# Rebalancing vector and scalar work in the recurrent phase: decay square, key-input high part, square, and the order of the residual steps

A Trainium2 kernel in raw Bass, reviewed for correctness before it was run.

## The reference

~~~python
import jax, jax.numpy as jnp
from jax import lax
import numpy as np
D_MODEL = 1024
BATCH = 1
SEQ = 2048
DEPTH = 2
DEC_BATCH = 1
DEC_SEQ = 64
PAST_LEN = 2048
CHUNK = 64
N_A_LAYERS = DEPTH // 2
N_B_LAYERS = DEPTH - N_A_LAYERS
D_RNN = D_MODEL
GATE_BLOCK = 256
N_GATE_BLOCKS = D_RNN // GATE_BLOCK
CONV_W = 4
LRU_C = 8.0
HEAD_DIM = 64
N_HEADS = D_MODEL // HEAD_DIM
N_KV = 2
GROUP = N_HEADS // N_KV
WINDOW = 128
WIN_CHUNKS = WINDOW // CHUNK
EPS = 1e-6
NEG = -1e30
kernel_name = "yoco_rglru_swa_sink_stream_step"
def _rmsnorm(x, g):
    xf = x.astype(jnp.float32)
    y = xf * lax.rsqrt(jnp.mean(xf * xf, axis=-1, keepdims=True) + EPS)
    return (y * g.astype(jnp.float32)).astype(x.dtype)
def _causal_conv(u, buf, w, b):
    t = u.shape[1]
    up = jnp.concatenate([buf.astype(u.dtype), u], axis=1)
    out = b
    for j in range(CONV_W):
        out = out + w[j] * up[:, j:j + t]
    return out, up[:, -(CONV_W - 1):]
def _block_diag(u, w, b):
    bsz, t, _ = u.shape
    ub = u.reshape(bsz, t, N_GATE_BLOCKS, GATE_BLOCK)
    return jnp.einsum('btnc,ncd->btnd', ub, w).reshape(bsz, t, D_RNN) + b
def _rglru(u, h0, w_gx, b_gx, w_ga, b_ga, lam):
    uf = u.astype(jnp.float32)
    i_t = jax.nn.sigmoid(_block_diag(u, w_gx, b_gx).astype(jnp.float32))
    r_t = jax.nn.sigmoid(_block_diag(u, w_ga, b_ga).astype(jnp.float32))
    log_a = LRU_C * r_t * jax.nn.log_sigmoid(lam.astype(jnp.float32))
    a = jnp.exp(log_a)
    mult = jnp.sqrt(-jnp.expm1(2.0 * log_a))
    bx = mult * i_t * uf
    bx = bx.at[:, 0].add(a[:, 0] * h0.astype(jnp.float32))
    def combine(l, r):
        return (l[0] * r[0], r[0] * l[1] + r[1])
    _, h = lax.associative_scan(combine, (a, bx), axis=1)
    return h, h[:, -1]
def _layer_a(x, conv_buf, h0, norm_g, w_in, cw, cb, w_gx, b_gx, w_ga, b_ga, lam, w_out):
    u = _rmsnorm(x, norm_g) @ w_in
    xb, gate = jnp.split(u, 2, axis=-1)
    xc, new_buf = _causal_conv(xb, conv_buf, cw, cb)
    h, h_last = _rglru(xc, h0, w_gx, b_gx, w_ga, b_ga, lam)
    y = (h * jax.nn.silu(gate.astype(jnp.float32))).astype(x.dtype) @ w_out
    return x + y, new_buf.astype(conv_buf.dtype), h_last.astype(h0.dtype)
def _shared_kv(x, norm_g, w_kv, k_norm):
    bsz, t, _ = x.shape
    kv = _rmsnorm(x, norm_g) @ w_kv
    k, v = jnp.split(kv, 2, axis=-1)
    k = _rmsnorm(k.reshape(bsz, t, N_KV, HEAD_DIM), k_norm)
    v = v.reshape(bsz, t, N_KV, HEAD_DIM)
    return k, v
def _sink_attention(q, k, v, sink, valid):
    s = jnp.einsum('bnqhgd,bnkhd->bnhgqk', q.astype(jnp.float32), k.astype(jnp.float32))
    s = s * (HEAD_DIM ** -0.5)
    s = jnp.where(valid[None, :, None, None, None, :], s, NEG)
    sk = sink.astype(jnp.float32).reshape(1, 1, N_KV, GROUP, 1, 1)
    m = jnp.maximum(jnp.max(s, axis=-1, keepdims=True), sk)
    p = jnp.exp(s - m)
    denom = jnp.sum(p, axis=-1, keepdims=True) + jnp.exp(sk - m)
    return jnp.einsum('bnhgqk,bnkhd->bnqhgd', p / denom, v.astype(jnp.float32))
def _band_attend(q, k, v, sink):
    bsz, s = q.shape[:2]
    nc = s // CHUNK
    qc = q.reshape(bsz, nc, CHUNK, N_KV, GROUP, HEAD_DIM)
    pad = ((0, 0), (WINDOW, 0), (0, 0), (0, 0))
    kp = jnp.pad(k, pad).reshape(bsz, nc + WIN_CHUNKS, CHUNK, N_KV, HEAD_DIM)
    vp = jnp.pad(v, pad).reshape(bsz, nc + WIN_CHUNKS, CHUNK, N_KV, HEAD_DIM)
    kb = jnp.concatenate([kp[:, j:j + nc] for j in range(WIN_CHUNKS + 1)], axis=2)
    vb = jnp.concatenate([vp[:, j:j + nc] for j in range(WIN_CHUNKS + 1)], axis=2)
    key_pos = (jnp.arange(nc)[:, None] * CHUNK
               + jnp.arange((WIN_CHUNKS + 1) * CHUNK)[None, :] - WINDOW)
    o = _sink_attention(qc, kb, vb, sink, key_pos >= 0)
    return o.reshape(bsz, s, N_HEADS * HEAD_DIM)
def _step_attend(q, k_all, v_all, sink):
    bsz, t = q.shape[:2]
    qc = q.reshape(bsz, 1, t, N_KV, GROUP, HEAD_DIM)
    valid = jnp.ones((1, k_all.shape[1]), dtype=bool)
    o = _sink_attention(qc, k_all[:, None], v_all[:, None], sink, valid)
    return o.reshape(bsz, t, N_HEADS * HEAD_DIM)
def _layer_b(x, k_att, v_att, is_prompt, norm_g, w_in, q_norm, sink, w_out):
    bsz, t, _ = x.shape
    u = _rmsnorm(x, norm_g) @ w_in
    q, gate = jnp.split(u, 2, axis=-1)
    q = _rmsnorm(q.reshape(bsz, t, N_HEADS, HEAD_DIM), q_norm)
    if is_prompt:
        o = _band_attend(q, k_att, v_att, sink)
    else:
        o = _step_attend(q, k_att, v_att, sink)
    y = (o * jax.nn.silu(gate.astype(jnp.float32))).astype(x.dtype) @ w_out
    return x + y
def _trunk(x, conv_state, h_state, k_cache, v_cache, is_prompt, params):
    (norm_a, w_in_a, conv_w, conv_b, w_gate_x, b_gate_x, w_gate_a, b_gate_a, lru_lambda,
     w_out_a, norm_kv, w_kv, k_norm, norm_b, w_in_b, q_norm, sinks, w_out_b) = params
    new_conv, new_h = [], []
    k_att = v_att = k_buf = v_buf = None
    for layer in range(DEPTH):
        if layer < N_A_LAYERS:
            i = layer
            x, cbuf, hl = _layer_a(x, conv_state[i], h_state[i], norm_a[i], w_in_a[i], conv_w[i],
                                   conv_b[i], w_gate_x[i], b_gate_x[i], w_gate_a[i], b_gate_a[i],
                                   lru_lambda[i], w_out_a[i])
            new_conv.append(cbuf)
            new_h.append(hl)
        else:
            if layer == N_A_LAYERS:
                k_new, v_new = _shared_kv(x, norm_kv, w_kv, k_norm)
                if is_prompt:
                    k_att, v_att = k_new, v_new
                else:
                    k_att = jnp.concatenate([k_cache.astype(k_new.dtype), k_new], axis=1)
                    v_att = jnp.concatenate([v_cache.astype(v_new.dtype), v_new], axis=1)
                k_buf, v_buf = k_att[:, -WINDOW:], v_att[:, -WINDOW:]
            j = layer - N_A_LAYERS
            x = _layer_b(x, k_att, v_att, is_prompt, norm_b[j], w_in_b[j], q_norm[j], sinks[j],
                         w_out_b[j])
    return x, jnp.stack(new_conv), jnp.stack(new_h), k_buf, v_buf
def setup_inputs(seed: int = 0) -> dict:
    key = jax.random.key(seed)
    ks = jax.random.split(key, 32)
    f32 = jnp.float32
    nrm = lambda k, shape, scale: jax.random.normal(k, shape, f32) * scale
    u = jax.random.uniform(ks[14], (N_A_LAYERS, D_RNN), f32, 0.9, 0.999)
    return {
        "x_prompt": nrm(ks[0], (BATCH, SEQ, D_MODEL), 1.0),
        "x_sample": nrm(ks[1], (DEC_BATCH, DEC_SEQ, D_MODEL), 1.0),
        "state_conv": nrm(ks[2], (N_A_LAYERS, DEC_BATCH, CONV_W - 1, D_RNN), 1.0),
        "state_rglru": nrm(ks[3], (N_A_LAYERS, DEC_BATCH, D_RNN), 0.5),
        "cache_k_win": nrm(ks[4], (DEC_BATCH, WINDOW, N_KV, HEAD_DIM), 1.0),
        "cache_v_win": nrm(ks[5], (DEC_BATCH, WINDOW, N_KV, HEAD_DIM), 1.0),
        "norm_a": 1.0 + nrm(ks[6], (N_A_LAYERS, D_MODEL), 0.02),
        "w_in_a": nrm(ks[7], (N_A_LAYERS, D_MODEL, 2 * D_RNN), D_MODEL ** -0.5),
        "conv_w": nrm(ks[8], (N_A_LAYERS, CONV_W, D_RNN), CONV_W ** -0.5),
        "conv_b": nrm(ks[9], (N_A_LAYERS, D_RNN), 0.02),
        "w_gate_x": nrm(ks[10], (N_A_LAYERS, N_GATE_BLOCKS, GATE_BLOCK, GATE_BLOCK), GATE_BLOCK ** -0.5),
        "b_gate_x": nrm(ks[11], (N_A_LAYERS, D_RNN), 0.02),
        "w_gate_a": nrm(ks[12], (N_A_LAYERS, N_GATE_BLOCKS, GATE_BLOCK, GATE_BLOCK), GATE_BLOCK ** -0.5),
        "b_gate_a": nrm(ks[13], (N_A_LAYERS, D_RNN), 0.02),
        "lru_lambda": jnp.log(u) - jnp.log1p(-u),
        "w_out_a": nrm(ks[15], (N_A_LAYERS, D_RNN, D_MODEL), D_RNN ** -0.5),
        "norm_kv": 1.0 + nrm(ks[16], (D_MODEL,), 0.02),
        "w_kv": nrm(ks[17], (D_MODEL, 2 * N_KV * HEAD_DIM), D_MODEL ** -0.5),
        "k_norm": 1.0 + nrm(ks[18], (HEAD_DIM,), 0.02),
        "norm_b": 1.0 + nrm(ks[19], (N_B_LAYERS, D_MODEL), 0.02),
        "w_in_b": nrm(ks[20], (N_B_LAYERS, D_MODEL, 2 * N_HEADS * HEAD_DIM), D_MODEL ** -0.5),
        "q_norm": 1.0 + nrm(ks[21], (N_B_LAYERS, HEAD_DIM), 0.02),
        "sinks": nrm(ks[22], (N_B_LAYERS, N_HEADS), 0.5),
        "w_out_b": nrm(ks[23], (N_B_LAYERS, N_HEADS * HEAD_DIM, D_MODEL), (N_HEADS * HEAD_DIM) ** -0.5),
    }
def reference(x_prompt, x_sample, state_conv, state_rglru, cache_k_win, cache_v_win,
              norm_a, w_in_a, conv_w, conv_b, w_gate_x, b_gate_x, w_gate_a, b_gate_a, lru_lambda,
              w_out_a, norm_kv, w_kv, k_norm, norm_b, w_in_b, q_norm, sinks, w_out_b):
    params = (norm_a, w_in_a, conv_w, conv_b, w_gate_x, b_gate_x, w_gate_a, b_gate_a, lru_lambda,
              w_out_a, norm_kv, w_kv, k_norm, norm_b, w_in_b, q_norm, sinks, w_out_b)
    bp = x_prompt.shape[0]
    conv0 = jnp.zeros((N_A_LAYERS, bp, CONV_W - 1, D_RNN), x_prompt.dtype)
    h0 = jnp.zeros((N_A_LAYERS, bp, D_RNN), x_prompt.dtype)
    y_prompt, conv_p, h_p, k_p, v_p = _trunk(x_prompt, conv0, h0, None, None, True, params)
    y_sample, conv_s, h_s, k_s, v_s = _trunk(x_sample, state_conv, state_rglru, cache_k_win,
                                             cache_v_win, False, params)
    return (y_prompt, y_sample, conv_p, h_p, k_p, v_p, conv_s, h_s, k_s, v_s)
_drawn_inputs = setup_inputs
def setup_inputs(seed=0):
    import zlib
    import numpy as np
    out = dict(_drawn_inputs(seed))
    spreads = {}
    factors = {'b_gate_x': 7.186,
     'b_gate_a': 8.0,
     'norm_kv': 2.853,
     'k_norm': 2.835,
     'norm_b': 8.0,
     'q_norm': 8.0,
     'sinks': 8.0}
    for name, (base, spread) in spreads.items():
        noise = np.random.default_rng([zlib.crc32(name.encode()), seed]).standard_normal(out[name].shape)
        drawn = base * np.exp(spread * noise) if base else spread * noise
        out[name] = __import__('jax').numpy.asarray(drawn.astype(out[name].dtype))
    for name, factor in factors.items():
        out[name] = (out[name] * factor).astype(out[name].dtype)
    return out
~~~

## The kernel before

This version passed the check below.

Parts that the change does not touch are left out, as marked.

~~~python
from contextlib import ExitStack
import concourse.bass as bass
from concourse import mybir
from concourse.alu_op_type import AluOpType as ALU
F32 = mybir.dt.float32
F32R = mybir.dt.float32r
ACT = mybir.ActivationFunctionType
AX = mybir.AxisListType
P = 128
D = 1024
NB = D // P
SAMPLE = 64
PROMPT = 2048
TOTAL = SAMPLE + PROMPT
WINDOW = 128
CHUNK = 64
HEAD = 64
CONV = 4
HALO = CONV - 1
EPS = 1e-6
PT = 352
PN = TOTAL // PT
RT = 264
RN = TOTAL // RT
AT = 256
AN = PROMPT // AT
NG = 4
SLOTS_A, SLOTS_B, SLOTS_C = 8, 6, 2
UNITS_IN_A, UNITS_GATE, UNITS_KV, UNITS_OUT_A = 16, 4, 2, 8
U_A1 = 0
U_GATE = U_A1 + UNITS_IN_A
U_KV = U_GATE + UNITS_GATE
U_OUT_A = U_KV + UNITS_KV
U_B1 = U_OUT_A + UNITS_OUT_A
U_OUT_B = U_B1 + 16
UNITS = U_OUT_B + 8
# ... lines 37 to 54 left out
def build(nc, A):
    stack = ExitStack()
    with stack:
        def sem(name):
            return stack.enter_context(nc.semaphore(name))
        def sems(name, n):
            return [sem(f"{name}{i}") for i in range(n)]
        def tensors(where):
            def sb(name, shape, dt=F32):
                return where.enter_context(nc.sbuf_tensor(name, shape, dt))
# ... lines 65 to 85 left out
        banks = [stack.enter_context(nc.psum_tensor(f"bank{i}", [P, 512], F32)) for i in range(4, 8)]
        s_banks = stack.enter_context(nc.psum_tensor("s_banks", [P, 4, 512], F32))
        bank = [s_banks[:, i, :] for i in range(4)] + [b[:, :] for b in banks]
        N_CONST = 3
        G_A, G_KV, G_B, B_X, B_A, LAM, CB, H0, KN, QN = range(10)
        CW = 10
# ... lines 92 to 104 left out
        w_lo_b = msb("w_lo_b", [P, SLOTS_B, D], F32R)
        def slot(k, extra=None):
            if k < SLOTS_A:
                return w_hi_a[:, k, :], w_lo_a[:, k, :]
# ... lines 109 to 283 left out
        def high_input(eng, m, s, par, blk):
# ... lines 285 to 288 left out
            nc.scalar.activation(m.hi[par][:, blk, :], m.x[:, blk % nx, :], ACT.Copy,
                                 scale=vec[:, m.gain, blk:blk + 1]).then_inc(m.x_hi, 1)
            need(eng, m.sq_added, n)
            nc.scalar.activation(m.sq[:, 0, :], m.x[:, blk % nx, :], ACT.Square).then_inc(m.sq_done, 1)
        def low_input(eng, m, s, par, blk):
            nx, n = m.x.shape[1], NB * s + blk
            eng.wait_ge(m.x_hi, n + 1)
            nc.vector.scalar_tensor_tensor(out=m.lo[par][:, blk, :], in0=m.x[:, blk % nx, :],
                                           scalar=vec[:, m.gain, blk:blk + 1], in1=m.hi[par][:, blk, :].bitcast(F32),
                                           op0=ALU.mult, op1=ALU.subtract).then_inc(m.x_lo, 1)
            eng.wait_ge(m.sq_done, n + 1)
            if blk == 0:
                need(eng, m.ms_done, s)
                nc.vector.tensor_copy(m.acc[:, 0, :], m.sq[:, 0, :]).then_inc(m.sq_added, 1)
            else:
                eng.wait_ge(m.sq_added, n)
                nc.vector.tensor_tensor(m.acc[:, 0, :], m.acc[:, 0, :], m.sq[:, 0, :], ALU.add)\
                  .then_inc(m.sq_added, 1)
        def run_project(eng, m, body):
            if m.first_weights:
# ... lines 309 to 335 left out
        def project_scalar(eng, m, after):
            def body(s, par):
                t = s - 1
                if known(s, 1, PN):
                    eng.wait_ge(m.ms_done, t + 1)
                    need(eng, m.evacuated, 2 * NB * t)
                    nc.scalar.activation(m.std[:, :], m.sum_bank[:, 0:PT], ACT.Sqrt, scale=1.0 / D,
                                         bias=eps[:, 0:1]).then_inc(m.std_done, 1)
                for j in range(2 * NB):
                    if known(s, 1, PN):
                        if m.heads and j < NB:
                            eng.wait_ge(m.evacuated, 2 * NB * t + j + 1)
                            need(eng, m.qms_done, NB * t + j - 1)
                            nc.scalar.activation(m.q2[:, j % 2, :], m.q[:, j % 4, :], ACT.Square)\
                              .then_inc(m.q2_done, 1)
                    blk = input_place(s, j)
                    if blk is not None:
                        if m.heads and blk == 0 and isinstance(s, int) and s == 1:
                            eng.wait_ge(recurrent_stored, 1)
                        high_input(eng, m, s, par, blk)
                    if known(s, 1, PN):
                        if m.heads and 2 <= j < NB + 2:
# ... lines 358 to 360 left out
                            nc.scalar.activation(m.qstd[:, :], bank[5 + q % 2][:, 0:PT], ACT.Sqrt,
                                                 scale=1.0 / HEAD, bias=eps[:, 0:1]).then_inc(m.qstd_done, 1)
                        if j >= NB:
                            eng.wait_ge(m.evacuated, 2 * NB * t + j + 1)
# ... lines 365 to 371 left out
        LW_TERMS = 8
        LW_STEPS = 5 + 2 * LW_TERMS + 4
        def decays(eng):
# ... lines 375 to 380 left out
            e, z, z2, acc, tmp = (lw[:, k, :] for k in (1, 2, 3, 4, 5))
            step(nc.vector.tensor_scalar(tmp, e, 2.0, None, ALU.add))
            step(nc.vector.reciprocal(tmp, tmp))
            step(nc.vector.tensor_tensor(z, e, tmp, ALU.mult))
            step(nc.vector.tensor_tensor(z2, z, z, ALU.mult))
            step(nc.vector.memset(acc, 1.0 / (2 * LW_TERMS + 1)))
            for k in range(LW_TERMS - 1, -1, -1):
                step(nc.vector.tensor_tensor(acc, acc, z2, ALU.mult))
                step(nc.vector.tensor_scalar(acc, acc, 1.0 / (2 * k + 1), None, ALU.add))
            step(nc.vector.tensor_tensor(acc, acc, z, ALU.mult))
            step(nc.vector.tensor_scalar(tmp, vec[:, LAM, :], -1.0, 0.0, ALU.mult, ALU.max))
            step(nc.vector.scalar_tensor_tensor(out=tmp, in0=acc, scalar=2.0, in1=tmp, op0=ALU.mult, op1=ALU.add))
            nc.vector.tensor_scalar(neg_decay[:, :], tmp, -4.0, None, ALU.mult)
            nc.vector.tensor_scalar(decay[:, :], tmp, 4.0, None, ALU.mult).then_inc(lw_step, 1)
        def project_vector(eng, m, after):
            def norm_head(t, q):
# ... lines 397 to 402 left out
            def continue_input(s, par, j):
                blk = input_place(s, j)
                if blk is not None:
                    if m.heads and blk == 0 and isinstance(s, int) and s == 1:
                        eng.wait_ge(recurrent_stored, 1)
# ... lines 408 to 439 left out
            def branch(s, t, j):
# ... lines 441 to 458 left out
                for tap in range(CONV):
                    if tap:
                        eng.wait_ge(m.conv_step, base + len(parts) * tap)
                    for w0, o, width in parts:
                        x = m.xb[:, q, w0 + tap:w0 + tap + width]
                        out = m.out[:, place(j), o:o + width]
                        if tap == 0:
                            op = nc.vector.tensor_scalar(out, x, vec[:, CW, j:j + 1], vec[:, CB, j:j + 1],
                                                         ALU.mult, ALU.add)
                        else:
                            op = nc.vector.scalar_tensor_tensor(out=out, in0=x, scalar=vec[:, CW + tap, j:j + 1],
                                                                in1=out, op0=ALU.mult, op1=ALU.add)
                        if tap < CONV - 1:
# ... lines 472 to 480 left out
        def project_tensor(eng, m, after):
# ... lines 482 to 486 left out
            def body(s, par):
# ... lines 488 to 490 left out
                for j in range(2 * NB):
# ... lines 492 to 501 left out
                    if j == 0:
                        eng.wait_ge(m.sq_added, NB * (t + 1))
                        need(eng, m.std_done, t)
                        nc.tensor.matmul(m.sum_bank[:, 0:PT], ones[:, :], m.acc[:, 0, :], start=True, stop=True)\
# ... lines 506 to 510 left out
        VECTOR_UNITS = 4
# ... lines 512 to 514 left out
        SLOTS_IN_B = (list(range(UNITS_GATE)) + list(range(UNITS_GATE + UNITS_KV, SLOTS_A + SLOTS_B))
                      + list(range(UNITS_GATE, UNITS_GATE + UNITS_KV)) + [SLOTS_A + SLOTS_B, SLOTS_A + SLOTS_B + 1])
        SLOTS_OUT_B = [k for k in SLOTS_IN_B if k < SLOTS_A]
        def slot_of(u):
# ... lines 519 to 522 left out
            return slot(SLOTS_IN_B[u - U_B1], b1.extra) if u < U_OUT_B else slot(SLOTS_OUT_B[u - U_OUT_B])
        def high_part(eng, u, freed=None, count=0):
            eng.wait_ge(raw_loaded[u % 2], 16 * (u // 2 + 1))
            if freed is not None:
                eng.wait_ge(freed, count)
            nc.scalar.activation(slot_of(u)[0], raw[:, u % 2, :], ACT.Copy).then_inc(w_high, 1)
        def low_part(eng, ops, u):
            high, low = slot_of(u)
# ... lines 531 to 542 left out
        def input_place(s, j):
            blk = j if isinstance(s, int) and s == 0 else j - 3
            return blk if known(s, 0, PN - 1) and 0 <= blk < NB else None
        def project_unit(m, s, j):
            if not isinstance(s, int):
                return None
            if m.first_weights and s == 0 and j in (0, 2, 4, 6, 8):
                return (m.unit + j // 2,)
            if m.first_weights and s == 1 and j + 5 < 2 * NB:
                return (m.unit + 5 + j,)
            if not m.first_weights and s == 1 and 1 <= j <= 7:
                return m.unit + 8 + j, r.kv_mm, NB * RN
            if s == PN and j:
                last_use = SLOTS_IN_B if m.heads else list(range(2 * NB))
                for k in range(m.next_units):
                    if j == last_use.index(SLOTS_OUT_B[k] if m.heads else k) + 1:
                        return m.unit + 2 * NB + k, m.proj_done, 2 * NB * (PN - 1) + j
            return None
        def recurrent_units(s, g):
            own = {(1, 1): 11, (1, 2): 12, (1, 3): 13}
            behind = {(RN, 0): (0, 1), (RN, 2): (2,), (RN, 3): (3, 4), (RN + 1, 0): (5,), (RN + 1, 1): (6, 7),
                      (RN + 1, 3): (8,)}
            if not isinstance(s, int):
                return []
            if (s, g) in own:
                return [(U_GATE + own[s, g], a1.proj_done, 2 * NB * PN)]
            out = []
            for k in behind.get((s, g), ()):
                if k < UNITS_GATE:
                    freed, count = r.gates_done, 4 * NG * RN
                else:
                    freed, count = r.out_done, NB * (RN - 1) + k - UNITS_GATE + 1
                out.append((U_B1 + k, freed, count))
            return out
        xc_src = A["xc"].rearrange("(b p) t -> p b t", p=P)
        sga_src = A["sga"].rearrange("(b p) t -> p b t", p=P)
        x_src = A["xT"].rearrange("(b p) t -> p b t", p=P)
        x1_dst = A["x1"].rearrange("(b p) t -> p b t", p=P)
        conv0 = A["conv0"].rearrange("(b p) t -> p b t", p=P)
        def back_pair(s, g):
            t, pair, lag = (s - 1, g - 2, 1) if g >= 2 else (s - 2, g + 2, 2)
            return (t, 2 * pair) if known(s, lag, RN - 1 + lag) else None
        EARLY = {(PN, 9): 0, (PN, 13): 1}
        def run_recurrent(eng, turn, last, after=None):
            def body(s, par):
                for g in range(NG):
                    if not (isinstance(s, int) and s == 0 and g < len(EARLY)):
                        turn(s, par, g)
                    if after:
                        after(s, g)
            run_steps(eng, 2, RN - 2, last, body)
        def ahead(s, par, g):
            if g < NG - 1:
                return (s, g + 1) if known(s, 0, RN - 1) else None
            return (s + 1, 0) if known(s, 0, RN - 2) else None
        def queries_inputs(s, g):
            at = {(RN, 2): (0,), (RN, 3): (1, 2), (RN + 1, 0): (3, 4), (RN + 1, 1): (5, 6, 7)}
            return at.get((s, g), ()) if isinstance(s, int) else ()
        def lagged(s, par, g, d):
            if g >= d:
                return (s, par, g - d) if known(s, 0, RN - 1) else None
            return (s - 1, 1 - par, g - d + NG) if known(s, 1, RN) else None
        def recurrent_sync(eng):
            def load_branch(s, g):
                need(eng, r.ix_done, NG * (s - 1) + g + 1)
                eng.dma_start(r.xc[:, g, :, :], xc_src[:, 2 * g:2 * g + 2, cols(s * RT, RT)])\
                   .then_inc(r.xc_loaded[g], 16)
            def load_gate(s, g):
                n, q = NG * s + g, g % 2
                need(eng, r.y_done, n - 1)
                eng.dma_start(r.sg[:, q, :, :], sga_src[:, 2 * g:2 * g + 2, cols(s * RT, RT)])\
                   .then_inc(r.sg_loaded[q], 16)
            def load_x(pair, q):
                t, blk = pair[0], pair[1] + q
                need(eng, r.x1_stored[q], 16 * (NB // 2 * t + blk // 2))
                need(eng, r.sq_done, NB * t + blk - 1)
                need(eng, r.x1_low, NB * t + blk - 1)
                eng.dma_start(r.x1[:, q, :], x_src[:, blk, cols(t * RT, RT)]).then_inc(r.x_loaded[q], 16)
            def store_x1(pair, q):
                t, blk = pair[0], pair[1] + q
                eng.wait_ge(r.resid_done, NB * t + blk + 1)
                eng.dma_start(x1_dst[:, blk, cols(t * RT, RT)], r.x1[:, q, :]).then_inc(r.x1_stored[q], 16)
            def body(s, par):
                for g in range(NG):
                    if isinstance(s, int) and (s, g) == (RN + 1, 3):
                        for stored in r.x1_stored:
                            eng.wait_ge(stored, 16 * RN * NB // 2)
                        eng.sem_inc(r.x1_free, 1)
                    pair = back_pair(s, g)
                    behind = back_pair(s, g + 1) if g < NG - 1 else back_pair(s + 1, 0)
                    if g < 2 and known(s, 1, RN - 1):
                        load_branch(s, g + 2)
# ... lines 635 to 652 left out
                    if isinstance(s, int) and (s, g) == (RN, 2):
                        eng.wait_ge(r.y_low, NG * RN)
                        for stored in r.x1_stored:
                            eng.wait_ge(stored, 16 * NB)
# ... lines 657 to 661 left out
            def start():
                eng.wait_ge(a1.proj_done, 2 * NB * (PN - 1))
                for stored in a1.stored[0:2]:
                    eng.wait_ge(stored, 16 * NB // 2)
                for g in range(NG):
                    load_branch(0, g)
            def start_gates():
# ... lines 669 to 671 left out
                    eng.wait_ge(stored, 16 * NB // 2)
                load_gate(0, 0)
                load_gate(0, 1)
            project_sync(eng, a1, {0: start, NB: start_gates})
            run_steps(eng, 2, RN - 2, RN + 2, body)
            for state, name in ((halo_sample, "conv_sample"), (halo, "conv_prompt")):
                eng.dma_start(A[name].rearrange("(b p) t -> p b t", p=P), state[:, :, :]).then_inc(misc_stored, 16)
            eng.wait_ge(r.h_kept, NG * RN)
            eng.dma_start(A["h_prompt"], h_last[:, :]).then_inc(misc_stored, 16)
            eng.dma_start(A["h_sample"], h_sample[:, :]).then_inc(misc_stored, 16)
            eng.wait_ge(misc_stored, 64)
            eng.wait_ge(r.v_stored, 16 * RN)
            eng.wait_ge(r.k_stored, 16 * RN)
            for i in range(2):
                eng.wait_ge(r.x1_stored[i], 16 * RN * NB // 2)
            eng.sem_inc(recurrent_stored, 1)
        def recurrent_vector(eng):
            def high(s, g):
                n, q = NG * s + g, g % 2
                eng.wait_ge(r.xc_loaded[g], 16 * (s + 1))
                need(eng, r.gates_done, 4 * (n - 1))
                nc.vector.tensor_copy(r.xc_hi[:, q, :, :], r.xc[:, g, :, :]).then_inc(r.xc_high, 1)
            def one_minus(s, par, g):
                n, q = NG * s + g, g % 2
                eng.wait_ge(r.a2_done, n + 1)
                nc.vector.scalar_tensor_tensor(out=r.th[:, q, :, :], in0=r.tr[:, q, :, :], scalar=1.0,
                                               in1=r.th[:, q, :, :], op0=ALU.add, op1=ALU.mult).then_inc(r.m2_done, 1)
            def gated_input(s, par, g):
                n, q = NG * s + g, g % 2
                eng.wait_ge(r.gates_read, 4 * n + 4)
                nc.vector.scalar_tensor_tensor(out=r.ti[:, q, :, :], in0=r.ti[:, q, :, :], scalar=1.0,
                                               in1=r.xc[:, g, :, :], op0=ALU.add, op1=ALU.mult).then_inc(r.ix_done, 1)
            def scan(s, par, g):
                n, q = NG * s + g, g % 2
                first = isinstance(s, int) and s == 0
                eng.wait_ge(r.bx_done, n + 1)
                need(eng, r.h_kept, n - NG + 1)
                for blk in range(2):
                    c = 2 * g + blk
                    if first:
                        nc.vector.tensor_tensor_scan(r.th[:, q, blk, 0:SAMPLE], r.a[:, q, blk, 0:SAMPLE],
                                                     r.ti[:, q, blk, 0:SAMPLE], vec[:, H0, c:c + 1],
                                                     ALU.mult, ALU.add)
                        i = nc.vector.tensor_tensor_scan(r.th[:, q, blk, SAMPLE:RT], r.a[:, q, blk, SAMPLE:RT],
                                                         r.ti[:, q, blk, SAMPLE:RT], 0.0, ALU.mult, ALU.add)
                    else:
                        i = nc.vector.tensor_tensor_scan(r.th[:, q, blk, :], r.a[:, q, blk, :], r.ti[:, q, blk, :],
                                                         h_last[:, c:c + 1], ALU.mult, ALU.add)
                    i.then_inc(r.scan_done, 1)
                eng.wait_ge(r.scan_done, 2 * n + 2)
                if first:
                    nc.vector.tensor_copy(h_sample[:, 2 * g:2 * g + 2], r.th[:, q, :, SAMPLE - 1])
                nc.vector.tensor_copy(h_last[:, 2 * g:2 * g + 2], r.th[:, q, :, RT - 1]).then_inc(r.h_kept, 1)
            def y_high(s, par, g):
                n, q = NG * s + g, g % 2
                eng.wait_ge(r.y_done, n + 1)
                need(eng, r.out_done, NB * (s - 1))
                nc.vector.tensor_copy(r.y_hi[par][:, 2 * g:2 * g + 2, :], r.th[:, q, :, :]).then_inc(r.y_high, 1)
            def residual(pair, q):
                t, blk = pair[0], pair[1] + q
                mth = NB * t + blk
                eng.wait_ge(r.out_done, mth + 1)
                eng.wait_ge(r.x_loaded[q], 16 * (NB // 2 * t + blk // 2 + 1))
                nc.vector.tensor_tensor(r.x1[:, q, :], bank[4 + q][:, 0:RT], r.x1[:, q, :], ALU.add)\
                  .then_inc(r.resid_done, 1)
                eng.wait_ge(r.resid_done, mth + 1)
                need(eng, r.kv_mm, mth - 1)
                nc.vector.tensor_scalar(r.x1_hi[:, q, :], r.x1[:, q, :], vec[:, G_KV, blk:blk + 1], None, ALU.mult)\
                  .then_inc(r.x1_high, 1)
                need(eng, r.sq_added, mth - 1)
                nc.vector.tensor_tensor(r.sq[:, q, :], r.x1[:, q, :], r.x1[:, q, :], ALU.mult).then_inc(r.sq_done, 1)
                eng.wait_ge(r.x1_high, mth + 1)
                nc.vector.scalar_tensor_tensor(out=r.x1_lo[:, q, :], in0=r.x1[:, q, :],
                                               scalar=vec[:, G_KV, blk:blk + 1], in1=r.x1_hi[:, q, :].bitcast(F32),
                                               op0=ALU.mult, op1=ALU.subtract).then_inc(r.x1_low, 1)
            def add_square(pair, q):
                t, blk = pair[0], pair[1] + q
                mth = NB * t + blk
                eng.wait_ge(r.sq_done, mth + 1)
                if blk == 0:
                    need(eng, r.ms_done, t)
                    nc.vector.tensor_copy(r.acc[:, :], r.sq[:, q, :]).then_inc(r.sq_added, 1)
                else:
                    eng.wait_ge(r.sq_added, mth)
                    nc.vector.tensor_tensor(r.acc[:, :], r.acc[:, :], r.sq[:, q, :], ALU.add).then_inc(r.sq_added, 1)
            def tail_read(t):
                eng.wait_ge(r.std_done, t + 1)
                need(eng, r.kv_read, 2 * t)
                nc.vector.reciprocal(r.rstd[:, :], r.std[:, :]).then_inc(r.rstd_done, 1)
                eng.wait_ge(r.rstd_done, t + 1)
                eng.wait_ge(r.kv_mm, NB * (t + 1))
                need(eng, r.k_stored, 16 * t)
                nc.vector.tensor_tensor(r.k[:, :], bank[6][:, 0:RT], r.rstd[:, :], ALU.mult).then_inc(r.kv_read, 1)
                need(eng, r.v_stored, 16 * t)
                nc.vector.tensor_tensor(r.v[:, :], bank[7][:, 0:RT], r.rstd[:, :], ALU.mult).then_inc(r.kv_read, 1)
                eng.wait_ge(r.kv_read, 2 * t + 1)
                need(eng, r.kms_done, t)
                nc.vector.tensor_tensor(r.k2[:, :], r.k[:, :], r.k[:, :], ALU.mult).then_inc(r.k2_done, 1)
            def tail_norm(t):
                eng.wait_ge(r.kstd_done, t + 1)
                nc.vector.reciprocal(r.std[:, :], r.std[:, :]).then_inc(r.krec_done, 1)
                eng.wait_ge(r.krec_done, t + 1)
                nc.vector.scalar_tensor_tensor(out=r.k[:, :], in0=r.k[:, :], scalar=vec[:, KN, 0:1], in1=r.std[:, :],
                                               op0=ALU.mult, op1=ALU.mult).then_inc(r.k_done, 1)
            def turn(s, par, g):
                one, two, pair = lagged(s, par, g, 1), lagged(s, par, g, 2), back_pair(s, g)
                if isinstance(s, int) and (s, g) == (0, 0):
                    high(0, 0)
                if ahead(s, par, g):
                    high(*ahead(s, par, g))
                if one:
                    one_minus(*one)
                if two:
                    scan(*two)
                if one:
                    gated_input(*one)
                if pair:
                    residual(pair, 0)
                if two:
                    y_high(*two)
                if known(s, 2, RN + 1) and g == 2:
                    tail_read(s - 2)
                if known(s, 2, RN + 1) and g == 3:
                    tail_norm(s - 2)
                if pair:
                    add_square(pair, 0)
                    residual(pair, 1)
                    add_square(pair, 1)
            def after_project(s, j):
                if isinstance(s, int) and (s, j) == (PN, NB):
                    decays(eng)
                if isinstance(s, int) and (s, j) in ((PN, 7), (PN, 12)):
                    turn(0, 0, 0 if j == 7 else 1)
            def after_slot(s, g):
                for blk in queries_inputs(s, g):
                    low_input(eng, b1, 0, 0, blk)
            project_vector(eng, a1, after_project)
            run_recurrent(eng, turn, RN + 2, after_slot)
            eng.wait_ge(r.x1_free, 1)
        def recurrent_scalar(eng):
            def multiplier(s, par, g):
                n, q = NG * s + g, g % 2
                eng.wait_ge(r.m2_done, n + 1)
                nc.scalar.activation(r.th[:, q, :, :], r.th[:, q, :, :], ACT.Sqrt, scale=0.25).then_inc(r.mult_done, 1)
            def gates(s, g):
                n, q = NG * s + g, g % 2
                need(eng, r.scan_done, 2 * (n - 1))
                for mat, dst in enumerate((r.ti, r.tr)):
                    for blk in range(2):
                        c = 2 * g + blk
                        eng.wait_ge(r.gates_done, 4 * n + 2 * mat + blk + 1)
                        nc.scalar.activation(dst[:, q, blk, :], bank[2 * mat + blk][:, 0:RT], ACT.Tanh, scale=0.5,
                                             bias=half_bias[:, mat, c:c + 1]).then_inc(r.gates_read, 1)
                eng.wait_ge(r.gates_read, 4 * n + 4)
                for blk in range(2):
                    c = 2 * g + blk
                    nc.scalar.activation(r.a[:, q, blk, :], r.tr[:, q, blk, :], ACT.Exp, scale=neg_decay[:, c:c + 1],
                                         bias=neg_decay[:, c:c + 1]).then_inc(r.decayed, 1)
                need(eng, r.y_low, n - 1)
                for blk in range(2):
                    c = 2 * g + blk
                    nc.scalar.activation(r.th[:, q, blk, :], r.tr[:, q, blk, :], ACT.Tanh, scale=decay[:, c:c + 1],
                                         bias=decay[:, c:c + 1]).then_inc(r.decayed, 1)
                eng.wait_ge(r.decayed, 4 * n + 4)
                nc.scalar.activation(r.tr[:, q, :, :], r.a[:, q, :, :], ACT.Square).then_inc(r.a2_done, 1)
            def turn(s, par, g):
                one, t = lagged(s, par, g, 1), s - 2
                if isinstance(s, int) and (s, g) == (0, 0):
                    eng.wait_ge(lw_step, LW_STEPS)
                if one:
                    multiplier(*one)
                if known(s, 2, RN + 1) and g == 2:
                    eng.wait_ge(r.ms_done, t + 1)
                    need(eng, r.k_done, t)
                    nc.scalar.activation(r.std[:, :], bank[5][:, 0:RT], ACT.Sqrt, scale=1.0 / D,
                                         bias=eps[:, 0:1]).then_inc(r.std_done, 1)
                if known(s, 2, RN + 1) and g == 3:
                    eng.wait_ge(r.rstd_done, t + 1)
                    eng.wait_ge(r.kms_done, t + 1)
                    nc.scalar.activation(r.std[:, :], bank[5][:, 0:RT], ACT.Sqrt, scale=1.0 / HEAD,
                                         bias=eps[:, 0:1]).then_inc(r.kstd_done, 1)
                if known(s, 0, RN - 1):
                    gates(s, g)
                for unit in recurrent_units(s, g):
                    high_part(eng, *unit)
            def after_project(s, j):
                if isinstance(s, int) and (s, j) in EARLY:
                    turn(0, 0, EARLY[s, j])
            def after_slot(s, g):
                for blk in queries_inputs(s, g):
                    high_input(eng, b1, 0, 0, blk)
            project_scalar(eng, a1, after_project)
            run_recurrent(eng, turn, RN + 2, after_slot)
        def recurrent_gpsimd(eng):
            def low(s, g):
                n, q = NG * s + g, g % 2
                eng.wait_ge(r.xc_high, n + 1)
                need(eng, r.gates_done, 4 * (n - 1))
                nc.gpsimd.tensor_tensor(r.xc_lo[:, q, :, :], r.xc[:, g, :, :],
                                        r.xc_hi[:, q, :, :].bitcast(F32), ALU.subtract).then_inc(r.xc_low, 1)
            def output(s, par, g):
                n, q = NG * s + g, g % 2
                eng.wait_ge(r.h_kept, n + 1)
                eng.wait_ge(r.sg_loaded[q], 16 * (2 * s + g // 2 + 1))
                nc.gpsimd.tensor_tensor(r.th[:, q, :, :], r.th[:, q, :, :], r.sg[:, q, :, :], ALU.mult)\
                  .then_inc(r.y_done, 1)
# ... lines 878 to 881 left out
            def scan_input(s, par, g):
                n, q = NG * s + g, g % 2
                eng.wait_ge(r.ix_done, n + 1)
                eng.wait_ge(r.mult_done, n + 1)
# ... lines 886 to 906 left out
        def recurrent_tensor(eng):
            def gates(s, g):
                n, q = NG * s + g, g % 2
                eng.wait_ge(w_split, U_GATE + g + 1)
                eng.wait_ge(r.xc_low, n + 1)
# ... lines 912 to 920 left out
            def kv(t, blk):
                mth = NB * t + blk
                eng.wait_ge(r.x1_low, mth + 1)
                if blk == 0:
                    need(eng, r.kv_read, 2 * t)
                    eng.wait_ge(w_split, U_KV + 2)
                for o in range(2):
                    w = slot(UNITS_GATE + o)
                    for i, (pw, px) in enumerate(three):
                        mm = nc.tensor.matmul(bank[6 + o][:, 0:RT], w[pw][:, blk * P:(blk + 1) * P],
                                              (r.x1_hi, r.x1_lo)[px][:, blk % 2, :],
                                              start=(blk == 0 and i == 0), stop=(blk == NB - 1 and i == 2))
                mm.then_inc(r.kv_mm, 1)
            def out(t, tp, blk):
                mth = NB * t + blk
                if blk == 0:
                    eng.wait_ge(r.y_low, NG * (t + 1))
                if blk == 1:
                    need(eng, r.std_done, t)
                if blk == 3:
                    need(eng, r.kstd_done, t)
                eng.wait_ge(w_split, U_OUT_A + blk + 1)
                need(eng, r.resid_done, mth - 1)
                w = slot(UNITS_GATE + UNITS_KV + blk)
                for i, (kt, (pw, px)) in enumerate((kt, c) for kt in range(NB) for c in three):
# ... lines 946 to 948 left out
            def token_sum(t):
                eng.wait_ge(r.sq_added, NB * (t + 1))
                eng.wait_ge(r.resid_done, NB * (t + 1))
                nc.tensor.matmul(bank[5][:, 0:RT], ones[:, :], r.acc[:, :], start=True, stop=True)\
                  .then_inc(r.ms_done, 1)
            def key_sum(t, last):
                eng.wait_ge(r.k2_done, t + 1)
                if not last:
                    eng.wait_ge(r.resid_done, NB * (t + 1) + 2)
                nc.tensor.matmul(bank[5][:, 0:RT], head_ones[:, :], r.k2[:, :], start=True, stop=True)\
                  .then_inc(r.kms_done, 1)
            def turn(s, par, g):
                pair, tail = back_pair(s, g), known(s, 2, RN + 1)
                if isinstance(s, int) and (s, g) == (0, 0):
                    eng.wait_ge(a1.std_done, PN)
# ... lines 964 to 987 left out
            run_recurrent(eng, turn, RN + 2)
            eng.wait_ge(r.gates_read, 4 * NG * RN)
            project_tensor(eng, b1, after_queries)
        q_src = A["qn"].rearrange("(b p) t -> p b t", p=P)
# ... lines 992 to 995 left out
        LAST = AN + 1
# ... lines 997 to 1000 left out
        def lagged_unit(s, par, i, d):
            if i >= d:
                return s, par, i - d
            if isinstance(s, int) and s == 0:
                return None
            return s - 1, 1 - par, units(s - 1) + i - d
        def out_bank(ts, blk):
            return bank[6] if isinstance(ts, int) and ts == AN and blk % 2 else bank[7]
        def out_block(s, i):
            if i < 2:
                return (s - 2, NB - 2 + i) if known(s, 3, LAST) else None
            return (s - 1, i - 2) if known(s, 2, LAST - 1) else None
        def attention_sync(eng):
            def tile(s, par, parts=range(4)):
# ... lines 1015 to 1046 left out
            def start():
                eng.wait_ge(b1.proj_done, 2 * NB * (PN - 1))
                eng.wait_ge(b1.x_lo, NB * PN)
                eng.wait_ge(b1.sq_done, NB * PN)
                for stored in b1.stored:
                    eng.wait_ge(stored, 16 * NB // 2)
# ... lines 1053 to 1291 left out
        def attention_scalar(eng):
# ... lines 1293 to 1315 left out
            def read_pt_a(s, i):
                u = unit_of(s, i)
                eng.wait_ge(m.t_done, u + 1)
                need(eng, m.pv_done, u)
                nc.scalar.activation(m.pt_a[:, :], bank[4][:, :], ACT.Copy).then_inc(m.pta_done, 1)
            def read_v(s, par):
                n = 1 if isinstance(s, int) and s == 0 else 4
                eng.wait_ge(m.vt_done, s + 1)
                nc.scalar.activation(m.v[par][:, 0:n, :], bank[4][:, 0:n * P].rearrange("p (a b) -> p a b", a=n),
                                     ACT.Copy).then_inc(m.va_done, 1)
            def body(s, par):
                for i in range(units(s)):
# ... lines 1328 to 1353 left out
        def _(eng):
            nc.disable_value_cache = True
            eng.dma_start(vec[:, :, :], A["vec"]).then_inc(const_loaded, 16)
            eng.dma_start(sink[:, :], A["sinks"]).then_inc(const_loaded, 16)
            eng.dma_start(halo[:, :, :], conv0).then_inc(const_loaded, 16)
# ... lines 1359 to 1379 left out
        def _(eng):
            eng.wait_ge(const_loaded, 16 * N_CONST)
            nc.scalar.activation(lw[:, 0, :], vec[:, LAM, :], ACT.Abs).then_inc(lw_act, 1)
            eng.wait_ge(lw_act, 1)
            nc.scalar.activation(lw[:, 1, :], lw[:, 0, :], ACT.Exp, scale=-1.0).then_inc(lw_act, 1)
            eng.wait_ge(const_made, 3)
            recurrent_scalar(eng)
# ... lines 1387 to 1389 left out
        def _(eng):
# ... lines 1391 to 1397 left out
            eng.wait_ge(const_loaded, 16 * N_CONST)
            nc.vector.tensor_scalar(neg_sink[:, :], sink[:, :], -1.0, None, ALU.mult).then_inc(const_made, 1)
            nc.vector.tensor_scalar(kq_scale[:, :], vec[:, QN, 0:1], HEAD ** -0.5, None, ALU.mult)\
              .then_inc(const_made, 1)
# ... lines 1402 to 1411 left out
INPUTS = {"xT": (D, TOTAL), "conv0": (D, HALO), "k0": (P, WINDOW), "v0": (P, WINDOW),
          "weights": (UNITS, P, D), "vec": (P, 16, NB), "sinks": (P, 8)}
OUTPUTS = {"yT": (D, TOTAL), "conv_prompt": (D, HALO), "conv_sample": (D, HALO), "h_prompt": (P, NB),
           "h_sample": (P, NB), "k_prompt": (P, WINDOW), "v_prompt": (P, WINDOW), "k_sample": (P, WINDOW),
           "v_sample": (P, WINDOW)}
SCRATCH = {"xc": (D, TOTAL), "sga": (D, TOTAL), "x1": (D, TOTAL), "qn": (D, TOTAL), "sgb": (D, TOTAL),
           "k": (P, TOTAL), "v": (P, TOTAL)}
def layout(inputs):
# ... lines 1420 to 1430 left out
    def heads(v):
        return np.tile(np.tile(v, 2)[:, None], (1, NB))
# ... lines 1433 to 1446 left out
def program(nc):
    aps = {}
    for kind, group in (("ExternalInput", INPUTS), ("ExternalOutput", OUTPUTS), ("Internal", SCRATCH)):
        for name, shape in group.items():
            aps[name] = nc.dram_tensor(f"{name}_dram", shape, F32, kind=kind).ap()
# ... lines 1452 to 1472 left out
~~~

## The change

The change evens out the load of the recurrent phase. The scalar engine takes over the rounded high part of `x1` and its square in `keys_high`, and the vector engine takes over the square of the decay inside `one_minus`. The second block of each pair is finished one slot later, through `pair_before`. The vector engine's slot is reordered so that residual, gating and low-part work fill each other's waits.

~~~diff
--- before.py
+++ after.py
@@ -581,8 +581,10 @@
         conv0 = A["conv0"].rearrange("(b p) t -> p b t", p=P)
         def back_pair(s, g):
             t, pair, lag = (s - 1, g - 2, 1) if g >= 2 else (s - 2, g + 2, 2)
             return (t, 2 * pair) if known(s, lag, RN - 1 + lag) else None
+        def pair_before(s, g):
+            return back_pair(s, g - 1) if g else back_pair(s - 1, NG - 1)
         EARLY = {(PN, 9): 0, (PN, 13): 1}
         def run_recurrent(eng, turn, last, after=None):
             def body(s, par):
                 for g in range(NG):
@@ -692,8 +694,11 @@
                 need(eng, r.gates_done, 4 * (n - 1))
                 nc.vector.tensor_copy(r.xc_hi[:, q, :, :], r.xc[:, g, :, :]).then_inc(r.xc_high, 1)
             def one_minus(s, par, g):
                 n, q = NG * s + g, g % 2
+                eng.wait_ge(r.decayed, 4 * n + 4)
+                nc.vector.tensor_tensor(r.tr[:, q, :, :], r.a[:, q, :, :], r.a[:, q, :, :], ALU.mult)\
+                  .then_inc(r.a2_done, 1)
                 eng.wait_ge(r.a2_done, n + 1)
                 nc.vector.scalar_tensor_tensor(out=r.th[:, q, :, :], in0=r.tr[:, q, :, :], scalar=1.0,
                                                in1=r.th[:, q, :, :], op0=ALU.add, op1=ALU.mult).then_inc(r.m2_done, 1)
             def gated_input(s, par, g):
@@ -733,14 +738,11 @@
                 eng.wait_ge(r.out_done, mth + 1)
                 eng.wait_ge(r.x_loaded[q], 16 * (NB // 2 * t + blk // 2 + 1))
                 nc.vector.tensor_tensor(r.x1[:, q, :], bank[4 + q][:, 0:RT], r.x1[:, q, :], ALU.add)\
                   .then_inc(r.resid_done, 1)
-                eng.wait_ge(r.resid_done, mth + 1)
-                need(eng, r.kv_mm, mth - 1)
-                nc.vector.tensor_scalar(r.x1_hi[:, q, :], r.x1[:, q, :], vec[:, G_KV, blk:blk + 1], None, ALU.mult)\
-                  .then_inc(r.x1_high, 1)
-                need(eng, r.sq_added, mth - 1)
-                nc.vector.tensor_tensor(r.sq[:, q, :], r.x1[:, q, :], r.x1[:, q, :], ALU.mult).then_inc(r.sq_done, 1)
+            def keys_low(pair, q):
+                t, blk = pair[0], pair[1] + q
+                mth = NB * t + blk
                 eng.wait_ge(r.x1_high, mth + 1)
                 nc.vector.scalar_tensor_tensor(out=r.x1_lo[:, q, :], in0=r.x1[:, q, :],
                                                scalar=vec[:, G_KV, blk:blk + 1], in1=r.x1_hi[:, q, :].bitcast(F32),
                                                op0=ALU.mult, op1=ALU.subtract).then_inc(r.x1_low, 1)
@@ -776,28 +778,33 @@
             def turn(s, par, g):
                 one, two, pair = lagged(s, par, g, 1), lagged(s, par, g, 2), back_pair(s, g)
                 if isinstance(s, int) and (s, g) == (0, 0):
                     high(0, 0)
+                last_pair = pair_before(s, g)
                 if ahead(s, par, g):
                     high(*ahead(s, par, g))
                 if one:
                     one_minus(*one)
+                if last_pair:
+                    keys_low(last_pair, 1)
+                    add_square(last_pair, 1)
                 if two:
                     scan(*two)
+                if pair:
+                    residual(pair, 0)
                 if one:
                     gated_input(*one)
-                if pair:
-                    residual(pair, 0)
                 if two:
                     y_high(*two)
+                if pair:
+                    keys_low(pair, 0)
+                    add_square(pair, 0)
                 if known(s, 2, RN + 1) and g == 2:
                     tail_read(s - 2)
                 if known(s, 2, RN + 1) and g == 3:
                     tail_norm(s - 2)
                 if pair:
-                    add_square(pair, 0)
                     residual(pair, 1)
-                    add_square(pair, 1)
             def after_project(s, j):
                 if isinstance(s, int) and (s, j) == (PN, NB):
                     decays(eng)
                 if isinstance(s, int) and (s, j) in ((PN, 7), (PN, 12)):
@@ -831,14 +838,24 @@
                 for blk in range(2):
                     c = 2 * g + blk
                     nc.scalar.activation(r.th[:, q, blk, :], r.tr[:, q, blk, :], ACT.Tanh, scale=decay[:, c:c + 1],
                                          bias=decay[:, c:c + 1]).then_inc(r.decayed, 1)
-                eng.wait_ge(r.decayed, 4 * n + 4)
-                nc.scalar.activation(r.tr[:, q, :, :], r.a[:, q, :, :], ACT.Square).then_inc(r.a2_done, 1)
+            def keys_high(pair, q):
+                t, blk = pair[0], pair[1] + q
+                mth = NB * t + blk
+                eng.wait_ge(r.resid_done, mth + 1)
+                need(eng, r.kv_mm, mth - 1)
+                nc.scalar.activation(r.x1_hi[:, q, :], r.x1[:, q, :], ACT.Copy, scale=vec[:, G_KV, blk:blk + 1])\
+                  .then_inc(r.x1_high, 1)
+                need(eng, r.sq_added, mth - 1)
+                nc.scalar.activation(r.sq[:, q, :], r.x1[:, q, :], ACT.Square).then_inc(r.sq_done, 1)
             def turn(s, par, g):
                 one, t = lagged(s, par, g, 1), s - 2
+                pair, last_pair = back_pair(s, g), pair_before(s, g)
                 if isinstance(s, int) and (s, g) == (0, 0):
                     eng.wait_ge(lw_step, LW_STEPS)
+                if last_pair:
+                    keys_high(last_pair, 1)
                 if one:
                     multiplier(*one)
                 if known(s, 2, RN + 1) and g == 2:
                     eng.wait_ge(r.ms_done, t + 1)
@@ -849,8 +866,10 @@
                     eng.wait_ge(r.rstd_done, t + 1)
                     eng.wait_ge(r.kms_done, t + 1)
                     nc.scalar.activation(r.std[:, :], bank[5][:, 0:RT], ACT.Sqrt, scale=1.0 / HEAD,
                                          bias=eps[:, 0:1]).then_inc(r.kstd_done, 1)
+                if pair:
+                    keys_high(pair, 0)
                 if known(s, 0, RN - 1):
                     gates(s, g)
                 for unit in recurrent_units(s, g):
                     high_part(eng, *unit)
~~~

## The check

The check is the build for the chip, then a run in the instruction-level simulator with its race detector on. The run must end, and the outputs must be finite and agree with the reference within bounds. The ways it can end:

A. it passes
B. a data race: two accesses to the same memory (SBUF, PSUM or DRAM) that nothing orders, a PSUM bank conflict among them
C. a semaphore race: a wait that different increments can meet, or an increment or clear that is not ordered with a wait and can change what the wait sees
D. deadlock or hang: instructions wait on each other for ever, whether the build finds the cycle, the simulator stops, or the run times out
E. NaN or inf turns up in an output or on the way
F. wrong values: finite, but they differ from the reference by more than the check allows
G. a read of memory that was never written or still holds another tile's data, or an access out of bounds
H. the build refuses the kernel: no space, an operand or instruction that the hardware rules do not allow, or a check of the builder such as low-precision accumulation
I. the chip stops the program with an error

## The review, before the run

**Decay square, `r.tr` and `r.a`.** The vector engine now waits `r.decayed >= 4*n + 4`. `gates(n)` gives exactly four increments (two Exp, two Tanh), all from the scalar engine in order. Both the readers of `tr` and the writers of `a` and `th` are therefore finished. The write to `tr` is followed by `wait_ge(r.a2_done, n + 1)` before it is read. Scalar's next write to the slot is held by `need(eng, r.scan_done, 2 * (n - 1))`, which follows `m2_done` through the multiplier and the scan. Safe.

**`x1_hi`, `x1_lo`, `sq`, `x1`.**
- `keys_high` waits `resid_done >= mth+1`, `kv_mm >= mth-1` and `sq_added >= mth-1`.
- `keys_low` no longer waits on `kv_mm` itself. It waits `x1_high >= mth+1`, which scalar raises only after its own `kv_mm` wait, so the reuse of `x1_lo` is ordered transitively.
- Scalar overwrites `x1_hi` after `kv(mth-2)`, which itself waited for `x1_low`.
- `load_x` still waits on `sq_done`, `x1_low` and `x1_stored`, so it covers the new scalar reads.
- No race found.

**Counts.** `x1_high` and `sq_done` come only from scalar, and `a2_done` only from vector. Per pair the order is (pair,0), then (pair,1) in the next slot before the next pair's block 0, so the counts stay in block order. The last block, (RN-1, 7), is finished at (RN+1, 2), which still runs. `pair_before(0, g)` gives None for g = 0 and 1. Every block is handled once.

**Numerics and rules.** `ACT.Copy` with a column scale into an F32R tile is the form `high_input` already uses. `a*a` replaces Square. PSUM reads are unchanged.

**Cross-engine order in steady state.** Scalar's `gates(s, g)` now sits behind `keys_high(pair, 0)`, which needs `out` of that pair. The vector turn (s, g) needs only `gates(s, g-1)`. This closes no cycle if PE does not need `gates_read` of (s, g) before that `out`. It also needs PE to run `key_sum` before the kv of block 2. `out` block 3 needs `kstd_done`, which makes a place just before it natural. That part of the tensor turn is not shown.

**Least trusted: the handover to the `b1` inputs at (RN, 2), with RN = 8.** The sync engine is unchanged, but the events it waits for have moved.
- `load_x` for block 3 of tile 7 has mth = 59. It needs `sq_done >= 58` and `x1_low >= 58`, which means block 1 (mth 57) must be finished.
- Before the change, block 1 was finished at the end of vector turn (8, 2).
- Now its square and high part run in `keys_high(last_pair, 1)` at scalar turn (8, 3), and its low part at vector turn (8, 3).
- Between these turns both engines run `after_slot(8, 2)`. There `queries_inputs` gives block 0, so scalar calls `high_input(eng, b1, 0, 0, 0)` and vector calls `low_input`. These need the first `b1` x tile.
- The block guarded by `(s, g) == (RN, 2)` in `recurrent_sync`, after `wait_ge(r.y_low, NG * RN)`, appears to load that tile. It stands at the end of the slot's body.
- `behind` is computed in that body, which suggests that `load_x(behind, 0)` and `load_x(behind, 1)` are issued before this block.

If so, the cycle is closed. Sync waits in `load_x((7, 2), 1)` for scalar's (8, 3). Scalar waits in `high_input` for the `b1` tile. That tile is queued behind sync's wait. Vector waits for `b1.x_hi`.

Earlier slots do not show this, because no `after_slot` work depends on a later sync load. The suspicion could be closed if block 1 of each pair is loaded in its own slot (`load_x(pair, 1)`). The shown lines do not prove that, and the old schedule allowed either form.

**Chances.** A 0.37, B 0.04, C 0.02, D 0.51, E 0.01, F 0.02, G 0.01, H 0.01, I 0.01.

Forecast: D

## The result

The version deadlocked.

~~~text
DeadlockException: Deadlock detected!
simulate(): machine quiescent with 23 timeline(s) still parked — deadlock:
  core 0 I-10414: parked on SemWait { wait: SyncWait { sync_type: semaphore, id: 186, ant_name: Some("b1_x_hi"), wait_mode: sem_ge_imm, wait_value: Some(1), wait_reg: None }, receive_overhead_ns: 7 }
  core 0 I-10416: parked on DeviceAcquire { device: Engine { engine: DVE, component: WAIT_STAGE }, role: OTHER, parts: DeviceParts { mask: 65535, mode: 0 } }
  core 0 I-10418: parked on DeviceAcquire { device: Engine { engine: DVE, component: WAIT_STAGE }, role: OTHER, parts: DeviceParts { mask: 65535, mode: 0 } }
  core 0 I-10420: parked on DeviceAcquire { device: Engine { engine: DVE, component: WAIT_STAGE }, role: OTHER, parts: DeviceParts { mask: 65535, mode: 0 } }
  core 0 I-17198: parked on DeviceAcquire { device: Engine { engine: PE, component: WAIT_STAGE }, role: OTHER, parts: DeviceParts { mask: 65535, mode: 0 } }
  core 0 I-17198: parked on SemWait { wait: SyncWait { sync_type: semaphore, id: 170, ant_name: Some("r_x1_low"), wait_mode: sem_ge_imm, wait_value: Some(58), wait_reg: None }, receive_overhead_ns: 29 }
  core 0 I-17199: parked on DeviceAcquire { device: Engine { engine: PE, component: WAIT_STAGE }, role: OTHER, parts: DeviceParts { mask: 65535, mode: 0 } }
  core 0 I-17200: parked on DeviceAcquire { device: Engine { engine: PE, component: WAIT_STAGE }, role: OTHER, parts: DeviceParts { mask: 65535, mode: 0 } }
  core 0 I-17201: parked on DeviceAcquire { device: Engine { engine: PE, component: WAIT_STAGE }, role: OTHER, parts: DeviceParts { mask: 65535, mode: 0 } }
  core 0 I-17202: parked on DeviceAcquire { device: Engine { engine: PE, component: WAIT_STAGE }, role: OTHER, parts: DeviceParts { mask: 65535, mode: 0 } }
  core 0 I-17203: parked on DeviceAcquire { device: Engine { engine: PE, component: WAIT_STAGE }, role: OTHER, parts: DeviceParts { mask: 65535, mode: 0 } }
  core 0 I-17205: parked on DeviceAcquire { device: Engine { engine: PE, component: WAIT_STAGE }, role: OTHER, parts: DeviceParts { mask: 65535, mode: 0 } }
  core 0 I-2750: parked on SemWait { wait: SyncWait { sync_type: semaphore, id: 171, ant_name: Some("r_sq_done"), wait_mode: sem_ge_imm, wait_value: Some(58), wait_reg: None }, receive_overhead_ns: 0 }
  core 0 I-5136: parked on SemWait { wait: SyncWait { sync_type: semaphore, id: 102, ant_name: Some("w_high"), wait_mode: sem_ge_imm, wait_value: Some(34), wait_reg: None }, receive_overhead_ns: 35 }
[cut]
~~~

## The repair

A later version passed the same check. Against the failing version:

~~~diff
--- before.py
+++ after.py
@@ -625,18 +625,27 @@
                 eng.wait_ge(r.resid_done, NB * t + blk + 1)
                 eng.dma_start(x1_dst[:, blk, cols(t * RT, RT)], r.x1[:, q, :]).then_inc(r.x1_stored[q], 16)
             def body(s, par):
                 for g in range(NG):
                     if isinstance(s, int) and (s, g) == (RN + 1, 3):
                         for stored in r.x1_stored:
                             eng.wait_ge(stored, 16 * RN * NB // 2)
                         eng.sem_inc(r.x1_free, 1)
                     pair = back_pair(s, g)
+                    if isinstance(s, int) and (s, g) == (RN, 2):
+                        eng.wait_ge(r.y_low, NG * RN)
+                        for stored in r.x1_stored:
+                            eng.wait_ge(stored, 16 * NB)
+                        for blk in range(4):
+                            load_input(eng, b1, 0, blk)
+                    for blk in {(RN, 3): (4,), (RN + 1, 0): (5, 6), (RN + 1, 1): (7,)}.get((s, g), ()) \
+                            if isinstance(s, int) else ():
+                        load_input(eng, b1, 0, blk)
                     behind = back_pair(s, g + 1) if g < NG - 1 else back_pair(s + 1, 0)
                     if g < 2 and known(s, 1, RN - 1):
                         load_branch(s, g + 2)
                     if g >= 2 and known(s, 0, RN - 2):
                         load_branch(s + 1, g - 2)
                     if pair:
                         store_x1(pair, 0)
                     if known(s, 0, RN - 1) and not (isinstance(s, int) and s == 0 and g < 2):
                         load_gate(s, g)
@@ -646,27 +655,18 @@
                         store_x1(pair, 1)
                     if behind:
                         load_x(behind, 1)
                     if known(s, 2, RN + 1) and g == 3:
                         t = s - 2
                         eng.wait_ge(r.kv_read, 2 * (t + 1))
                         eng.dma_start(A["v"][:, cols(t * RT, RT)], r.v[:, :]).then_inc(r.v_stored, 16)
                         eng.wait_ge(r.k_done, t + 1)
                         eng.dma_start(A["k"][:, cols(t * RT, RT)], r.k[:, :]).then_inc(r.k_stored, 16)
-                    if isinstance(s, int) and (s, g) == (RN, 2):
-                        eng.wait_ge(r.y_low, NG * RN)
-                        for stored in r.x1_stored:
-                            eng.wait_ge(stored, 16 * NB)
-                        for blk in range(4):
-                            load_input(eng, b1, 0, blk)
-                    for blk in {(RN, 3): (4,), (RN + 1, 0): (5, 6), (RN + 1, 1): (7,)}.get((s, g), ()) \
-                            if isinstance(s, int) else ():
-                        load_input(eng, b1, 0, blk)
             def start():
                 eng.wait_ge(a1.proj_done, 2 * NB * (PN - 1))
                 for stored in a1.stored[0:2]:
                     eng.wait_ge(stored, 16 * NB // 2)
                 for g in range(NG):
                     load_branch(0, g)
             def start_gates():
                 eng.wait_ge(a1.ms_done, PN)
                 eng.wait_ge(a1.halo_set, NB * PN)
~~~

## Which parts matter

Each of these was run through the same check:

- only the part of the repair at lines 634 to 634 (from `behind = back_pair(s, g + 1) if g < NG - 1 else back_pair(s + 1, 0)`) of the failing version: failed with a data race ("RaceCondition: Single-core race (core 0) / WRITE(b1_x) without proper synchronization with prior op WRITE(b1_x) that updates b1_x_loaded0 to 32, but this WRITE only waited on b1_x_loaded0 >= 16. Both are SDMA packets (numbered per (queue, engine) ring, over the whole run, in the order their producers registered them): prior is packets on HWDGE queue of SP (qSPDynamicHW) engines 0,1,2,3,4,5,6,7,8,9,10,11,12,13,14,15 (#345 on engine 0); current is packets on HWDGE queue of SP (qSPDynamicHW) engines 0,1,2,3,4,5,6,7,8,9,10,11,12,13,14,15 (#349 on engine 0): ")
- only the part of the repair at lines 655 to 663 (from `if isinstance(s, int) and (s, g) == (RN, 2):`) of the failing version: deadlocked, as before

## Why

The fault is a cycle between the order of `recurrent_sync`, which the change left alone, and the new place where a pair's second block is finished. With RN = 8, it closes in slot (8, 2).

**What the change moved.** The pair of slot (8, 2) is (7, 0), that is mth 56 and 57. Before, `residual(pair, 1)` made the high part, square and low part of mth 57 inside vector turn (8, 2). Now `keys_high(last_pair, 1)` makes the high part and the square in scalar turn (8, 3), and `keys_low(last_pair, 1)` the low part in vector turn (8, 3).

**Code order.**
- Sync, body (8, 2): `load_x(behind, 1)` first, then the `load_input(eng, b1, 0, blk)` loop for blocks 0 to 3. The repair's removed lines show this order.
- Scalar: turn (8, 2), then `after_slot(8, 2)` with `high_input` of `b1` block 0, then turn (8, 3) with `keys_high` of mth 57.
- Vector: turn (8, 2), then `after_slot(8, 2)` with `low_input` of block 0, then turn (8, 3) with `keys_low` of mth 57.

**Who waits for whom.** `behind` is (7, 2), so `load_x(behind, 1)` loads mth 59. It needs `r.sq_done` and `r.x1_low` at 8*7 + 3 - 1 = 58, so mth 57 must be finished. That stands behind scalar's `high_input`, which needs the `b1` tile. The tile's load stands behind sync's wait.

**The message.**
- `r_sq_done` at 58 is that `load_x` wait. The vector's `add_square` of mth 57 would use the same number, but the vector is held earlier.
- `b1_x_hi` at 1 is `low_input`, n = 0, with DVE instructions queued behind it.
- `r_x1_low` at 58 is PE's `kv` for mth 57, a victim.
- `w_high` at 34 fits unit U_B1 + 3 = 33, whose `high_part` belongs to scalar turn (8, 3).
- Scalar's own parked wait is not in the printed part.

**The repair.** It moves the `b1` loads to the head of the sync body, ahead of `load_x(behind, 1)`. The first load's wait on `r.y_low` is at NG * RN = 32. The lines that raise it are left out, but `out` of tile 7 waits for the same count before the residuals of vector turn (8, 2) can run, so it does not depend on slot (8, 3). This removes the cycle itself.

The runs of parts show that the move is one unit:
- Inserting the early loads alone leaves the old ones in place, so `b1_x` is loaded twice and the run ends in a write-write race. Packets #345 and #349 would fit the repeated block 0 followed, four loads later, by block 4 at the head of (8, 3), if each load takes one number. Sync would then have passed the old blocking point. Since `load_input` is not shown, that reading is inferred.
- Deleting the late loads alone leaves `high_input` without any load, and the run deadlocked. Its list is not printed.

**What the repair may not need.** The loads of blocks 4 to 7 moved too. Block 4 is first used in `after_slot(9, 0)`. At the end of (8, 3), `load_x` needs `sq_done` at 60, which scalar turn (9, 0) supplies before that use. At the end of (9, 0) it needs 62, which scalar turn (9, 1) supplies before blocks 5 and 6 are used in `after_slot(9, 1)`. The load of block 7 has no `load_x` in its slot. By this count, moving only the group for blocks 0 to 3 would break the cycle (not run).

The decay square in `one_minus` and the reordered `gated_input` have no part in the cycle, and the repair leaves them as they are.

## On a chip

It would hang on a chip as well. The cycle is made of semaphore waits in the instruction streams of sync, scalar and vector, and the Trainium skill's "Debugging Trainium Hangs" names an unsatisfiable set of semaphore waits as a cause of kernel hangs. No run on a chip is shown.

## The review in hindsight

The review forecast D and named the cycle that occurred. The deciding step was to distrust an engine that the diff does not touch: "The sync engine is unchanged, but the events it waits for have moved."

It then put numbers on one wait: "`load_x` for block 3 of tile 7 has mth = 59. It needs `sq_done >= 58` and `x1_low >= 58`". It located the producer of mth 57 one slot later and saw that `after_slot(8, 2)` stands between. The tool printed that same 58 on `r_sq_done`, and `b1_x_hi` at 1.

A link it could not read was whether `load_x(behind, 1)` precedes the `b1` loads in the body. It inferred this from where `behind` is computed and from the visible block at (RN, 2), and of the one way out it named, that block 1 of each pair is loaded in its own slot, it said "The shown lines do not prove that". The lines removed by the repair confirm the order.

Its reading of why earlier slots are safe also holds: there, no `after_slot` work depends on a later sync load.

## What to carry to other kernels

When work moves to a later slot on one engine, list every wait on the semaphores it raises, including those in engines the change does not touch. For each, check what the waiting engine issues after the wait and whether the producer needs any of it before it reaches the moved work. Look first at phase handovers, where a special case inserts work between two ordinary slots: the steady state can be sound while the last trips deadlock. When a load is moved to break such a cycle, the old one must go, since loading twice raced in the run here.
